# A change to a kernel

A Trainium2 kernel in raw Bass. Each change is traced through the code before it is run; then its result is given, and at the end why.

## The inputs

From the reference program:

~~~python
D_MODEL = 1024
BATCH = 1
SEQ = 512
DEPTH = 1
MIX_WIDTH = D_MODEL
HEAD_DIM = 64
NSA_HEADS = 8
NSA_KV_GROUPS = 2
HEADS_PER_GROUP = NSA_HEADS // NSA_KV_GROUPS
NSA_WIDTH = NSA_HEADS * HEAD_DIM
KV_WIDTH = NSA_KV_GROUPS * HEAD_DIM
CONV_WIDTH = MIX_WIDTH - NSA_WIDTH
CONV_GROUPS = CONV_WIDTH // HEAD_DIM
CONV_K = 3
CMP_STRIDE = 16
CMP_BLOCK = 2 * CMP_STRIDE
CMP_HIDDEN = 128
SLC_BLOCK = 64
SLC_TOPK = 8
WINDOW = 256
Q_BLOCK = 64
FORCE_BONUS = 1.0e4
N_BUCKETS = 32
MAX_DISTANCE = 128
MEM_HEADS = 4
MEM_HEAD_DIM = 64
MEM_WIDTH = MEM_HEADS * MEM_HEAD_DIM
MEM_LEN = 256
FFN_HIDDEN = -(-8 * D_MODEL // (3 * 256)) * 256
RMS_EPS = 1e-6
NEG_INF = -1e30
IN_SIZES = (NSA_WIDTH,) + (KV_WIDTH,) * 6 + (3 * NSA_HEADS,) + (CONV_WIDTH,) * 3
IN_WIDTH = sum(IN_SIZES)
IN_SPLITS = tuple(int(s) for s in np.cumsum(IN_SIZES)[:-1])
CHUNK = 64
LEFT_CHUNKS = 8
A_HEADS = 8
A_HEAD_DIM = 64
A_WIDTH = A_HEADS * A_HEAD_DIM
REL_CLIP = 128
B_HEADS = 4
B_HEAD_DIM = 128
def setup_inputs(seed=0):
    out = dict(first_inputs(seed))
    for name, value in second_inputs(seed + 1).items():
        if name != "x":
            out[name + "_2"] = value
    return out
def setup_inputs(seed=0):
    import zlib
    import numpy as np
    out = dict(_drawn_inputs(seed))
    spreads = {}
    factors = {'b_ada_2': 6.157,
     'norm1_g_2': 8.0,
     'conv_w_2': 4.907,
     'conv_b_2': 64.0,
     'b_igate_2': 64.0,
     'b_fgate_2': 5.329,
     'rel_bias_2': 8.0,
     'mlstm_norm_g_2': 22.005,
     'norm2_g_2': 8.0,
     'final_g_2': 7.875}
    for name, (base, spread) in spreads.items():
        noise = np.random.default_rng([zlib.crc32(name.encode()), seed]).standard_normal(out[name].shape)
        drawn = base * np.exp(spread * noise) if base else spread * noise
        out[name] = __import__('jax').numpy.asarray(drawn.astype(out[name].dtype))
    for name, factor in factors.items():
        out[name] = (out[name] * factor).astype(out[name].dtype)
    return out
~~~

## The kernel

This version passes the check below. Parts that the changes do not touch are left out, as marked.

~~~python
from contextlib import ExitStack
import math
import numpy as np
import concourse.bass as bass
from concourse import mybir
F32 = mybir.dt.float32
F32R = mybir.dt.float32r
U32 = mybir.dt.uint32
ALU = mybir.AluOpType
ACT = mybir.ActivationFunctionType
AX = mybir.AxisListType
P = 128
T = 512
NT = T // P
D = 1024
KD = D // P
NH, HD = 8, 64
NCMP = 31
NM = 256
MH = 4
FH = 2816
KF = FH // P
BH = 4
RING = 4
ARENA = 28400
LINE = 256
PH = 8
TOPK = 16
NE = 128
JB = 8
NB = NE // JB
# ... lines 32 to 38 stand in the diff
XC = 32
CC = PICKS * XC // P
TU = TD - XC
UP_ROWS = CC + PICKS
NEGATED = 8
GR = 7
GC = 6
WS = 4
AS = 4
PS = 4
LAST = 4
EPS = 1e-6
BIG = 1e30
QS = -0.125
SMALL = {}
def small_columns():
    at = 0
    for name, n in [("norm0", 8), ("norm1", 8), ("norm2", 8), ("norm3", 8), ("norm4", 8), ("norm5", 8),
                    ("mem_norm", 8), ("gn_nsa", 4), ("gn_conv", 4), ("conv_w", 12), ("b_ada", 48),
                    ("norm1_2", 8), ("conv_w2", 32), ("conv_b2", 8), ("mlstm_g", 4), ("norm2_2", 8),
                    ("final_g", 8), ("cond", 8), ("pe", 16), ("b_if", 2),
                    ("w2k", 256), ("w2v", 64)]:
        SMALL[name] = (at, n)
        at += n
    return at
N_SMALL = small_columns()
C_ID, C_ONE, C_IOTA, C_SEL, C_TRI, C_ROW = 0, 128, 256, 384, 896, 1024
N_CONST = 1025
def constants():
    c = np.zeros((P, N_CONST), np.float32)
    c[:, C_ID:C_ID + P] = np.eye(P)
    c[:, C_ONE:C_ONE + P] = 1.0
    c[:, C_IOTA:C_IOTA + P] = np.arange(P)
    for h in range(BH):
        c[h, C_SEL + h * P:C_SEL + (h + 1) * P] = 1.0
    s, t = np.meshgrid(np.arange(P), np.arange(P), indexing="ij")
    c[:, C_TRI:C_TRI + P] = np.where(s > t, BIG, 0.0)
    c[:, C_ROW] = np.arange(P) >= 31
    return c
def cols(v):
    return np.reshape(v, (-1, P)).T
def tile_k(w):
    k, n = w.shape
    return w.reshape(k // P, P, n // P, P).transpose(2, 1, 0, 3).reshape(n // P, P, -1)
def padded(tiles):
# ... lines 84 to 166 left out
def build(nc, weights, x_in, mem_in, smalls_in, consts_in, sel_in, win_in, cmp_in, band_in, out):
    ctx = ExitStack()
    with ctx:
        def sb(name, shape, dt=F32):
            return ctx.enter_context(nc.sbuf_tensor(name, shape, dt))
        def sem(name):
            return ctx.enter_context(nc.semaphore(name))
        gates_dram = nc.dram_tensor("gates_spread", (NB, P, TD // GT, JB, GT), F32, kind="Internal").ap()
# ... lines 175 to 197 left out
        arena = sb("arena", [P, ARENA])
        def at(first, *dims):
            n = int(np.prod(dims))
            assert first + n <= ARENA, (first, dims)
            v = arena[:, first:first + n]
            names = " ".join("abcd"[:len(dims)])
            return v if len(dims) == 1 else v.rearrange(
                f"p ({names}) -> p {names}", **{"abcd"[k]: dims[k] for k in range(len(dims))})
# ... lines 206 to 245 left out
        om_split = split("memory_out_split", arena_base, 16832, 2, 2, T)
        ff_gate = at(0, 2, T)
        yF = at(1024, 8, T)
        ff_split = split("hidden_layer_split", arena_base, 5120, 2, KF, T)
        qk2 = at(3520, 8, T)
        cv2 = at(7616, 8, T)
        sig_o = at(11712, 4, T)
        va = at(13760, NT, T)
        vb = at(15808, NT, BH, P + 1)
        bias_band = at(17920, NH, T)
        oa_tok = at(22016, NT, T)
        hb_tok = at(22016, NT, T)
        conv_acc = at(24064, 2, T)
        ya_split = split("ya_split", arena_base, 17920, 2, 4, T)
        yb_split = split("yb_split", arena_base, 24064, 2, 4, T)
        y2_split = split("y2_split", arena_base, 3520, 2, 8, T)
        gate_ab = at(0, 4, T)
        whole_weight = at(0, D)
        whole_bias = at(28288, 2)
        rows = at(26112, 4, T)
        WQK_AT = (0, 512, 896, 1152)
        row_f, row_i, row_a, row_b = (rows[0:BH, n, :] for n in range(4))
        tcol = at(28160, 64)
        wdec = sq
        mrow = (rms, full)
        wqk = at(0, 2, 1280)
        wdiag = at(2560, 2, P)
        den = at(28224, 64)
        head_sq = at(2816, NT, P)
        pq = at(0, 16, T)
        s_all = at(8192, NT, 16, P)
        kept = at(8192, NT, 16 * P)
        chosen = kept[:, :, 0:3 * P]
        expd = kept[:, :, 3 * P:4 * P]
        s_top = at(16384, NT, 16, TOPK)
        i_top = at(17408, NT, 16, TOPK).bitcast(U32)
        s_left = at(21056, 8, P)
        keys = at(26176, 2, D)
        cand = at(0, PH, NC)
        cand_left = at(896, PH, NC)
        eqs = at(2048, PH, TOPK, TOPK)
        best = at(4096, PH, TOPK)
        c_top = at(4224, P).bitcast(U32)
        c_bits = at(4352, 4, P).bitcast(U32)
        c_vals = at(4864, 5, P)
# ... lines 291 to 297 stand in the diff
        coef = at(20096, PICKS)
        gathered_rows = at(21056, GR, D)
        hot1 = at(0, HOT, P)
        hot2 = at(2048, HOT, P)
        stage = at(4096, 2, NB, GT * JB)
        act = at(20224, 2, TU)
        few_row_at = at(20928, CC)
        few_dots = at(20960, CC)
        few_wide = at(6144, 2, KD, P)
        few_gelu = at(14848, P)[P - XC:P]
        few_row_of = at(14976, P)[P - XC:P]
        few_rows = at(15104, P)[P - XC:P]
        gblk = at(0, 2, TD // GT, JB * GT)
        act_in = at(8192, AS, TD)
        weighed = at(10240, 2, TD)
        p_split = split("weighted_split", arena_base, 11264, PS, 2, TD)
        peer_tok = at(0, NT, D)
        late_split = split("late_weight_split", h_base, 0, WS, 2, D)
        bank = [ctx.enter_context(nc.psum_tensor(f"bank{n}", [P, T], F32)) for n in range(2)]
        few_x = ctx.enter_context(nc.psum_tensor("bank2_and_3", [P, 2 * T], F32))
        bank += [few_x[:, 0:T], few_x[:, T:2 * T]]
        bank += [ctx.enter_context(nc.psum_tensor(f"bank{n}", [P, T], F32)) for n in range(4, 6)]
        wide = ctx.enter_context(nc.psum_tensor("bank6_and_7", [P, 2 * T], F32))
# ... lines 321 to 327 stand in the diff
        rowmask = const[:, C_ROW:C_ROW + 1]
        def sm(name, k=0, n=1, rows=P):
            a = SMALL[name][0] + k
            return small[0:rows, a:a + n]
        smalls_in_sem = sem("small_vectors_loaded")
        consts_in_sem = sem("consts_loaded")
        zeroed = sem("rms_zeroed_at_first")
        x_loaded = [sem(f"x_loaded{k}") for k in range(KD)]
        rcol_done = sem("token_columns_done")
        rcol_ready = sem("token_columns_ready")
        ff_silu = sem("ff_silu")
        mem_loaded = sem("mem_loaded")
        mem_squared = sem("mem_squares_by_pool")
        bias_loaded = sem("bias_loaded")
        band_loaded = sem("band_loaded")
        tile_loaded = [sem(f"tile_loaded{n}") for n in range(RING)]
        raw_used = sem("whole_tiles_used")
        ada_used = sem("modulation_tiles_used")
        w_high = sem("before_high")
        w_ready = sem("before_split")
        w_used = sem("before_split_used")
        gated_copied = sem("first_gate_tile_times_gain")
        whole_copied = sem("whole_tile_times_gain")
        whole_shifted = sem("whole_tile_times_shift")
        whole_scaled = sem("whole_product_times_root")
        full_ready = sem("full_ready")
        high_ready = sem("high_ready")
        low_ready = sem("low_ready")
        bias_negated = sem("bias_negated")
        sq_ready = sem("square_ready")
        sq_summed = sem("square_summed")
        rstd_ready = sem("rstd_ready")
        normed = sem("normed")
        proj_done = sem("proj_done")
        evac_act = sem("evacuated_by_act")
        evac_dve = sem("evacuated_by_dve")
        act_chain = sem("act_chain")
        dve_chain = sem("dve_chain")
        q_high = sem("late_query_high")
        q_low = sem("late_query_low")
        k_high = sem("key_high")
        k_copied = sem("key_high_in_other_half")
        k_lowered = sem("key_low")
        logits_ready = sem("logits_ready")
        qk_done = sem("qk_done")
# ... lines 373 to 400 left out
        cmp_kv = sem("cmp_kv")
        cmp_done = sem("cmp_done")
        turned = sem("turned")
        mrow_out = sem("mrow_out")
        eps_set = sem("eps_set")
        x3_ready = sem("x3_ready")
        cond_ready = sem("cond_ready")
        ada_done = sem("ada_done")
        mod_ready = sem("modulation_ready")
        conv2_acc = sem("conv2_acc")
        conv2_ready = sem("conv2_ready")
        ones_ready = sem("ones_ready")
        rows_ln = sem("rows_ln")
        rows_m = sem("rows_m")
        rows_exp = sem("rows_exp")
        cols_done = sem("cols_done")
        cols_out = sem("cols_out")
        mrow_done = sem("mrow_done")
        diag_ready = sem("diag_ready")
        decay_ready = sem("decay_ready")
        lqk_done = sem("lqk_done")
        lqk_ready = sem("lqk_ready")
        lpv_done = sem("lpv_done")
        lnum_out = sem("lnum_out")
        hb_sq = sem("hb_square_mean")
        hb_inverse = sem("hb_inverse_rms")
        hb_ready = sem("hb_ready")
        f_row = sem("f_row_taken")
        og_sig = sem("output_gate_sigmoid")
        keys_loaded = sem("keys_loaded")
        score_done = sem("score_done")
        score_out = sem("score_out")
        best_ready = sem("best_ready")
        best_exp = sem("best_exp")
        chosen_ready = sem("chosen_ready")
        chosen_turned = sem("chosen_turned")
        chosen_out = sem("chosen_out")
        rows_ready = sem("rows_of_picks_ready")
        x_rows = sem("x_rows_in_bank")
        few_spread = sem("x_of_few_tokens_by_group")
        few_moved = sem("rows_and_dots_of_few_tokens_moved")
        gathered = [sem(f"rows_gathered{n}") for n in range(GR)]
        gather_used = sem("gathered_rows_used")
        dots_gelu = sem("dots_gelu")
        acc_copied = sem("gathered_sum_copied")
# ... lines 446 to 452 stand in the diff
        stored = [sem("gates_stored0"), sem("gates_stored1")]
        g_loaded = [sem("gates_loaded0"), sem("gates_loaded1")]
        w_hi_ready = sem("w_hi_ready")
        w_lo_ready = sem("w_lo_ready")
        w_lo_odd = sem("w_lo_of_odd_late_tiles_ready")
        expert_done = sem("expert_tile_done")
        gelu_ready = sem("gelu_ready")
        act_stored = [sem(f"act_stored{n}") for n in range(2)]
        act_loaded = [sem(f"act_loaded{n}") for n in range(AS)]
        weighed_ready = sem("weighed_ready")
        p_hi_ready = sem("p_hi_ready")
        p_lo_ready = sem("p_lo_ready")
        out_stored = sem("out_stored")
        PROJ = [("qk", "V" * 8, "0123"), ("conv", "V" * 12, "01"), ("vtok", "A" * 4, "2345"), ("w_out", "A" * 8, "01"),
                ("mk", "A" * 2, "01"), ("mv", "A" * 2, "23"), ("mq", "V" * 2, "01"), ("mo", "A" * 8, "01"),
                ("ffn", "VF" * KF, "2" + "10" * (KF - 1) + "1"), ("wd", "A" * 8, "01"),
                ("cv2", "A" * 8, "21010101"), ("if", "A", "01"), ("vb", "A" * 4, "2345"), ("va", "A" * 4, "2345"),
                ("og", "A" * 4, "67"), ("qk2", "A" * 8, "67"), ("branch", "AAVV" * KD, "0123"),
                ("w_out2", "V" * 8, "01"), ("pq", "A" * 16, "2101010101010101")]
        last_tile = {"vtok": lambda n: 3, "mv": lambda n: 1, "mo": lambda n: n // 4, "wd": lambda n: 3 * n + 2,
                     "ffn": lambda n: n - 1, "cv2": lambda n: n - 1, "pq": lambda n: n - 1,
                     "va": lambda n: 3, "vb": lambda n: 3, "branch": lambda n: n // 4 * 3 + (0, 1, 2, 2)[n % 4]}
        first, takers, bank_of, tile_of, tiles_ = {}, "", [], [], 0
        for name, who, banks in PROJ:
            first[name] = len(takers)
            takers += who
            bank_of += [int(banks[n % len(banks)]) for n in range(len(who))]
            tile_of += [tiles_ + last_tile.get(name, lambda n: n)(n) for n in range(len(who))]
            tiles_ = tile_of[-1] + 1
        assert tiles_ == KINDS.count("S")
        WHOLE = ("cv2", "pq")
        whole_at = [n for n, kind in enumerate(KINDS) if kind == "R"][-len(WHOLE):]
        gated_at = [n for n, kind in enumerate(KINDS) if kind == "R"][-len(WHOLE) - 1]
        last_job = {tile: j for j, tile in enumerate(tile_of) if j not in [first[name] for name in ("ffn",) + WHOLE]}
        def taken(j):
            who = takers[j]
            if who == "F":
                return full_ready, full_base["ff"] + takers[:j + 1].count(who)
            return (evac_act if who == "A" else evac_dve), takers[:j + 1].count(who)
        NORMS = [8, 4, 1, 8, 8, 8, 8, 8, 8, 8, 8]
        norm_base = [sum(NORMS[:n]) for n in range(len(NORMS) + 1)]
        SPLITS = [(0, 8), (1, 4), (2, 8), (4, 8), ("om", 2), (6, 8), ("ff", KF), (8, 8), ("yb", 4),
                  ("ya", 4), ("y2", 8), (9, 8)]
        split_base, at_ = {}, 0
        for name, n in SPLITS:
# ... lines 498 to 526 left out
        def wait(eng, semaphore, value):
            if not isinstance(value, int) or value > 0:
                eng.wait_ge(semaphore, value)
# ... lines 530 to 543 left out
        BATCHES = TD // HB
        FIRST_SPREAD = 56
        SPREAD_DOTS = TOP_DOTS + BATCHES * 3 // 2
        UP_DOTS = SPREAD_DOTS + 20
# ... lines 548 to 550 left out
        def dots_by(e):
            return min(UP_DOTS + e // 2 * 8 // 3, UP_ROWS)
# ... lines 553 to 555 left out
        def gather_after(j):
# ... lines 557 to 563 left out
            if n < UP_DOTS:
# ... lines 565 to 576 left out
        def _(sp):
            def load(n, slot):
                sp.dma_start(ring[:, slot, :], weights[n]).then_inc(tile_loaded[slot], 16)
# ... lines 580 to 587 left out
            for n in range(2, BEFORE):
                if n >= RING:
                    sp.wait_ge(*freed(n - RING))
                if n == BEFORE - 16:
                    sp.wait_ge(proj_done, first["w_out2"] + 1)
                    for half in range(2):
                        sp.dma_start(keys[:, half, :], weights[n_tiles - 2 + half]).then_inc(keys_loaded, 16)
# ... lines 595 to 601 left out
            def act_back(e):
                wait(sp, weighed_ready, e - AS + 1)
                sp.dma_start(act_in[:, e % AS, 0:TU], acts_dram[e]).then_inc(act_loaded[e % AS], 16)
            def gates(b, c):
                wait(sp, weighed_ready, (b - 1) * JB)
                groups = slice(c * (TD // GT // GC), (c + 1) * (TD // GT // GC))
                sp.dma_start(gblk[:, b % 2, groups], gates_dram[b][:, groups].rearrange("p g j t -> p g (j t)")).then_inc(g_loaded[b % 2], 16)
            for e in range(RING):
                tile(e)
            for e in range(NE):
                if e == FIRST_SPREAD + BATCHES + 4:
                    for n in range(2):
                        sp.wait_ge(stored[n], 16 * (TD // GT // 2))
                    sp.wait_ge(hot_used, TD)
# ... lines 616 to 650 left out
        def _(pool):
# ... lines 652 to 670 left out
            half = [slice(g * HD, (g + 1) * HD) for g in range(2)]
            def attention_parts():
                pool.wait_ge(logits_ready, U_WIN + 18)
                pool.wait_ge(proj_done, first["vtok"] + NT)
                for g in range(2):
                    nc.gpsimd.tensor_copy(k_twice[half[g], g, :], qk[half[g], 6, :]).then_inc(k_high, 1)
                    pool.wait_ge(k_high, g + 1)
                for n in range(NH):
                    g, m = n % 2, n // 2
                    nc.gpsimd.tensor_copy(q_split[half[g], m + 4 * g, :], qk[half[g], m, 2 * P:T]).then_inc(q_high, 1)
                    pool.wait_ge(q_high, n + 1)
                for g in range(2):
                    nc.gpsimd.tensor_tensor(k_low[half[g], :], qk[half[g], 6, :], k_twice[half[g], g, :],
# ... lines 684 to 730 left out
            def gather(j):
# ... lines 732 to 735 left out
                wait(pool, gather_used, j - GR + 1)
# ... lines 737 to 751 left out
        def _(act_e):
# ... lines 753 to 767 left out
            def root(idx, width, free=T):
                act_e.wait_ge(sq_summed, norm_base[idx + 1])
                wait(act_e, normed, plain_norms[idx])
                wait(act_e, low_ready, splits_before(idx))
# ... lines 772 to 808 left out
            split_tiles = [n for n, kind in enumerate(KINDS) if kind == "S"]
# ... lines 810 to 840 left out
            def softmax(u0, units, blocks, col, after=None, begun=0):
                for pair in range(units // 2 + 1):
                    for half in range(2):
                        i = 2 * pair + half
# ... lines 845 to 876 left out
            for kv in range(2):
# ... lines 878 to 884 left out
                else:
                    a.activation(hid_four[:, :, :, 0:NCMP], hidden_[:, 0:2].unsqueeze(2).to_broadcast([P, 2, 4, NCMP]),
# ... lines 887 to 936 left out
            def square_rows(t):
                act_e.wait_ge(head_out, G_SEL + t + 1)
                wait(act_e, o_square, t)
# ... lines 940 to 1115 left out
            weight_high(first["branch"] + 2, ahead=0)
            highs("ya", ya_split)
            for m in range(KD):
                j = first["branch"] + 4 * m
                for g in range(2):
                    jg = j + g
                    weight_high(jg)
                    act_e.wait_ge(proj_done, jg + 1)
                    wait(act_e, full_ready, full_base["y2"] + m if m else 0)
                    a.activation(gate_ab[:, g, :], bank[bank_of[jg]][:, :], ACT.Sigmoid).then_inc(evac_act, 1)
                    if g == 0 and m:
                        high("y2", m - 1, y2_split[:, 0, m - 1, :])
            weight_high(first["w_out2"], ahead=0)
            high("y2", KD - 1, y2_split[:, 0, KD - 1, :])
            log_exp_table()
            for k in range(KD):
                weight_high(first["w_out2"] + k)
                if k == KD - 1:
                    weight_high(first["pq"] + 1)
                act_e.wait_ge(*taken(first["w_out2"] + k))
                square(9, k, lambda k: xT[:, k, :])
            root(9, D)
            highs(9, h_split, shift=lambda k: mod[:, 24 + k:25 + k])
            def take_scores(m):
                act_e.wait_ge(score_done, m + 1)
                a.activation(s_all[:, :, m, :], bank[2 + m % 4].rearrange("p (a b) -> p a b", a=NT),
                             ACT.Copy).then_inc(score_out, 1)
            for m in range(16):
                if m == 0:
                    take_whole(1, pq[:, 0, :])
                else:
                    take(first["pq"] + m, pq[:, m, :])
                if m:
                    take_scores(m - 1)
            take_scores(15)
            def split_high(e):
                n = BEFORE + e
                act_e.wait_ge(tile_loaded[n % RING], 16 * (n // RING + 1))
                if e < NE + 2:
                    wait(act_e, expert_done, e - 1)
                else:
                    act_e.wait_ge(expert_done, max(NE, e - WS + 1))
                a.activation(split_of(e)[:, 0, :], ring[:, n % RING, :], ACT.Copy).then_inc(w_hi_ready, 1)
            def gelu(e):
                act_e.wait_ge(expert_done, e + 1)
# ... lines 1161 to 1177 stand in the diff
            split_high(1)
            def weighted_high(e):
                act_e.wait_ge(weighed_ready, e + 1)
                if e >= PS:
                    act_e.wait_ge(expert_done, NE + e - PS + 1)
                a.activation(p_split[:, e % PS, 0, :], weighed[:, e % 2, :], ACT.Copy).then_inc(p_hi_ready, 1)
            for e in range(NE):
                split_high(e + 2)
                gelu(e)
                if e == 0:
                    act_e.wait_ge(low_ready, split_base[9] + KD)
                    for part in range(2):
                        a.activation(few_wide[:, part].rearrange("p k (t g) -> p k t g", t=XC),
                                     h_split[:, part, :, T - XC:T].bitcast(F32).unsqueeze(3).to_broadcast(
                                         [P, KD, XC, P // XC]), ACT.Copy).then_inc(few_spread, 1)
                if e in (NE - 4, NE - 3):
                    weighted_high(e - (NE - 4))
                if e == FIRST_SPREAD - 4:
                    act_e.wait_ge(few_moved, 64)
                    a.activation(few_gelu, few_gelu, ACT.Gelu_apprx_tanh).then_inc(dots_gelu, 1)
                if e == FIRST_SPREAD - 3:
                    act_e.wait_ge(best_ready, 1)
                    a.activation(expd, expd, ACT.Exp).then_inc(best_exp, 1)
                if 0 <= e - FIRST_SPREAD < BATCHES:
                    for n in range(2):
                        stage_gates(2 * (e - FIRST_SPREAD) + n)
            for e in range(NE):
                if 0 < e < NE - 1:
                    split_high(NE + e + 1)
                if e == AXPY_FROM - 1:
                    act_e.wait_ge(gather_used, UP_ROWS)
                    a.activation(dots, dots, ACT.Gelu_apprx_tanh).then_inc(dots_gelu, 1)
                if 0 < e < NE - 1:
                    weighted_high(e + 1)
            log_exp_table()
            act_e.wait_ge(gather_used, UP_ROWS + PICKS)
            a.activation(peer_tok[:, 0, :], wide[:, :], ACT.Copy).then_inc(acc_copied, 1)
            for c in range(2):
                if c == 0:
                    act_e.wait_ge(half_done, NE)
                else:
                    act_e.wait_ge(expert_done, 2 * NE)
                for t in range(ND):
                    a.activation(peer_tok[:, 1 + t, c * T:(c + 1) * T], bank[OUT_BANK[c][t]][:, :],
                                 ACT.Copy).then_inc(peer_copied, 1)
# ... lines 1223 to 1227 left out
        def _(dve):
# ... lines 1229 to 1240 left out
            def value(name, k, make, free=T):
                n = split_base[name] + k
                wait(dve, low_ready, n - 1)
# ... lines 1244 to 1258 left out
            def norm(idx, src, dst, gain, free=T, shift=None, add=False):
                dve.wait_ge(rstd_ready, idx + 1)
                if idx in split_base:
                    def one(k, out_):
                        return v.scalar_tensor_tensor(out=out_, in0=src(k), scalar=gain(k), in1=rstd[:, 0:free],
                                                      op0=ALU.mult, op1=ALU.mult)
                    split_all(idx, one, dst, free, shift)
                    return
                for k in range(NORMS[idx]):
                    one = v.scalar_tensor_tensor(out=src(k) if add else dst(k), in0=src(k), scalar=gain(k),
                                                 in1=rstd[:, 0:free], op0=ALU.mult, op1=ALU.mult)
                    if add:
                        link(one)
                        v.tensor_tensor(dst(k), dst(k), src(k), ALU.add).then_inc(normed, 1)
                    else:
                        one.then_inc(normed, 1)
            def times_gain(tile_, gain, done):
                dve.wait_ge(tile_loaded[tile_ % RING], 16 * (tile_ // RING + 1))
                by_chunk = lambda w: w.rearrange("p (k m) -> p k m", k=KD)
                v.tensor_tensor(by_chunk(whole_weight), by_chunk(ring[:, tile_ % RING, :]),
                                gain.unsqueeze(2).to_broadcast([P, KD, P]), ALU.mult).then_inc(done, 1)
# ... lines 1280 to 1312 left out
            def leave(group, heads, col, where, gate=None, adds=None, scaled=False):
# ... lines 1314 to 1320 left out
                elif gate is not None:
                    by = rgate[:, col:col + heads]
                    link(v.tensor_tensor(by, rrec[:, col:col + heads], gate, ALU.mult))
                by = by.unsqueeze(2).to_broadcast([P, heads, HD])
# ... lines 1325 to 1364 left out
            for kv in range(2):
                v.tensor_copy(pairs[:, kv, :, 2, :].rearrange("p j (n e) -> p j n e", e=2),
                              sm("pe", 0, 16).rearrange("p (j e) -> p j e", e=2).unsqueeze(2).to_broadcast(
# ... lines 1368 to 1403 left out
            def window_out(t):
# ... lines 1405 to 1409 left out
                leave(G_WIN + t, NH, NH * t, o_heads(t), gate=gsig[:, t, 2:24:3])
            half = [slice(g * HD, (g + 1) * HD) for g in range(2)]
            def keys_in_other_half():
                dve.wait_ge(k_high, 2)
                for g in range(2):
                    v.tensor_copy(k_twice[half[1 - g], g, :], k_twice[half[g], g, :]).then_inc(k_copied, 1)
            def query_low(n):
                g, m = n % 2, n // 2
                dve.wait_ge(q_high, n + 1)
                v.tensor_tensor(q_split[half[1 - g], m + 4 * g, :], qk[half[g], m, 2 * P:T],
                                q_split[half[g], m + 4 * g, :], ALU.subtract).then_inc(q_low, 1)
# ... lines 1421 to 1430 left out
            for t in range(NT):
# ... lines 1432 to 1437 left out
                v.tensor_tensor(x, x, low_.unsqueeze(2).to_broadcast([P, NH, 32]),
# ... lines 1439 to 1453 left out
            def selected_out(t):
                leave(G_SEL + t, NH, 32 + NH * t, o_heads(t), gate=gsig[:, t, 1:24:3], adds=G_CMP + t)
# ... lines 1456 to 1493 left out
            def ada_tile(c):
# ... lines 1495 to 1500 left out
                if c % KD == 0:
                    wait(dve, ada_done, c // KD)
# ... lines 1503 to 1540 left out
            for k in range(8):
# ... lines 1542 to 1547 left out
                for d in range(1, 4):
                    one = v.scalar_tensor_tensor(out=y[:, d:T], in0=u[:, 0:T - d],
                                                 scalar=sm("conv_w2", 8 * (3 - d) + k), in1=y[:, d:T],
                                                 op0=ALU.mult, op1=ALU.add)
                    if d < 3:
                        link(one)
                    else:
                        one.then_inc(conv2_acc, 1)
# ... lines 1556 to 1573 left out
            def head_scaled(h):
                dve.wait_ge(hb_inverse, h + 1)
                mine = hb_tok[:, :, h * P:(h + 1) * P]
                v.tensor_tensor(mine, mine, den[:, 16 + 4 * h:20 + 4 * h].unsqueeze(2).to_broadcast([P, NT, P]),
# ... lines 1578 to 1656 left out
            def each(n, op):
                for g in range(n):
                    one = op(g)
                link(one)
# ... lines 1661 to 1668 left out
            def dots_to(n):
                while dotted[0] < n:
                    dot(dotted[0])
                    dotted[0] += 1
            def between(t):
                if dotted[0] < TOP_DOTS // ND * SEARCH_ORDER.index(t):
                    dots_to(dotted[0] + 1)
# ... lines 1676 to 1687 left out
            steps = bank[5][:, 0:TOPK].unsqueeze(1).to_broadcast(by_pick)
            by_head = lambda a: a.rearrange("p (h k) -> p h k", h=PH)
            for t in SEARCH_ORDER:
                tops = s_top[:, t].rearrange("p (h b) k -> p h b k", b=2)
                for lo, hi, c0, width in ((0, 4, 0, 16), (4, 16, 64, 4)):
                    shape = [P, PH, hi - lo, width]
                    one = v.tensor_tensor(cand[:, :, c0:c0 + (hi - lo) * width].rearrange("p h (a b) -> p h a b", b=width),
                                          tops[:, :, 0, lo:hi].unsqueeze(3).to_broadcast(shape),
                                          tops[:, :, 1, 0:width].unsqueeze(2).to_broadcast(shape), ALU.add)
                link(one)
# ... lines 1698 to 1709 left out
                v.tensor_tensor(by_head(expd[:, t]), best, best[:, :, 0:1].to_broadcast([P, PH, TOPK]), ALU.subtract)
# ... lines 1711 to 1723 left out
                link(v.tensor_tensor(rank[:, 1], rank[:, 1], c_vals[:, 3], ALU.add))
                between(t)
                found = bank[5][:, P:3 * P].rearrange("p (h b k) -> p h b k", h=PH, b=2)
                for half in range(2):
                    link(v.tensor_tensor(eqs.rearrange("p h k a -> p (h k) a"),
                                         rank[:, half].unsqueeze(2).to_broadcast(by_pick), steps, ALU.is_equal))
                    between(t)
                    link(v.tensor_tensor(eqs, eqs, found[:, :, half, :].unsqueeze(2).to_broadcast([P, PH, TOPK, TOPK]),
                                         ALU.mult))
                    between(t)
                    one = v.tensor_reduce(chosen[:, t, half * P:(half + 1) * P],
                                          eqs.rearrange("p h k a -> p (h k) a"), AX.X, ALU.add)
                    if t == SEARCH_ORDER[-1] and half:
                        one.then_inc(best_ready, 1)
                    else:
                        link(one)
                    between(t)
                if t == 0:
                    for n, base in enumerate((BEFORE + 2 * NE, BEFORE + NE)):
                        link(v.tensor_scalar(row_of[:, n, :], chosen[:, 0, P:2 * P], float(P), float(base * P),
                                             ALU.mult, ALU.add))
                        link(v.tensor_tensor(row_of[:, n, :], row_of[:, n, :], chosen[:, 0, 0:P], ALU.add))
                    v.tensor_copy(row_at, row_of).then_inc(rows_ready, 1)
                if t == SEARCH_ORDER[0]:
                    link(v.tensor_scalar(few_row_of, chosen[P - XC:P, t, P:2 * P], float(P), float((BEFORE + 2 * NE) * P),
                                         ALU.mult, ALU.add))
                    link(v.tensor_tensor(few_row_of, few_row_of, chosen[P - XC:P, t, 0:P], ALU.add))
                    v.tensor_copy(few_rows.bitcast(U32), few_row_of).then_inc(rows_ready, 1)
            dots_to(TOP_DOTS)
            dve.wait_ge(best_exp, 1)
            for t in range(NT):
                one = v.tensor_reduce(gsum[:, 0, t, :], by_head(expd[:, t]), AX.X, ALU.add)
            link(one)
            link(v.reciprocal(gsum[:, 1], gsum[:, 0]))
            for t in range(NT):
                gates_ = chosen[:, t, 2 * P:3 * P] if t else gate0
                one = v.tensor_tensor(by_head(gates_), by_head(expd[:, t]),
                                      gsum[:, 1, t, :].unsqueeze(2).to_broadcast([P, PH, TOPK]), ALU.mult)
                if t in (1, 2):
                    one.then_inc(chosen_ready, 1)
                else:
                    link(one)
                if t == SEARCH_ORDER[0]:
                    dve.wait_ge(dots_gelu, 1)
# ... lines 1768 to 1789 stand in the diff
            def axpy(j):
                n = UP_ROWS + j
                dve.wait_ge(gathered[n % GR], 16 * (n // GR + 1))
                rows_ = gathered_rows[:, n % GR, :]
                if j == 0:
                    v.tensor_scalar(wide[:, :], rows_, coef[:, 0:1], None, ALU.mult).then_inc(gather_used, 1)
                    return
                dve.wait_ge(gather_used, n)
                v.scalar_tensor_tensor(out=wide[:, :], in0=rows_, scalar=coef[:, j:j + 1], in1=wide[:, :],
                                       op0=ALU.mult, op1=ALU.add).then_inc(gather_used, 1)
            def weigh(e):
                b, j = divmod(e, JB)
                if j == 0:
                    dve.wait_ge(g_loaded[b % 2], 16 * GC * (b // 2 + 1))
                dve.wait_ge(act_loaded[e % AS], 16 * (e // AS + 1))
                wait(dve, p_lo_ready, e - 1)
                by_group = lambda x: x.rearrange("p (g t) -> p g t", t=GT)
                v.tensor_tensor(by_group(weighed[:, e % 2, :]), by_group(act_in[:, e % AS, :]),
                                gblk[:, b % 2, :, j * GT:(j + 1) * GT], ALU.mult).then_inc(weighed_ready, 1)
            def weighted_low(e):
                dve.wait_ge(p_hi_ready, e + 1)
                v.tensor_tensor(p_split[:, e % PS, 1, :], weighed[:, e % 2, :], p_split[:, e % PS, 0, :],
                                ALU.subtract).then_inc(p_lo_ready, 1)
            def odd_low(e):
                dve.wait_ge(w_hi_ready, e + 1)
                w = split_of(e)
                v.tensor_tensor(w[:, 1, :], ring[:, (BEFORE + e) % RING, :], w[:, 0, :],
                                ALU.subtract).then_inc(w_lo_odd, 1)
            weigh(0)
            weigh(1)
            weighted_low(0)
            odd_low(NE + 1)
            weighted_low(1)
            summed = 0
            for e in range(2, NE, 2):
                dve.wait_ge(w_hi_ready, NE + e + 1)
                if e == AXPY_FROM:
                    dve.wait_ge(dots_gelu, 2)
                    link(v.tensor_tensor(coef, dots, gate0, ALU.mult))
                dots_to(dots_by(e))
                while summed < axpys_by(e):
                    axpy(summed)
                    summed += 1
                weigh(e)
                weigh(e + 1)
                weighted_low(e)
                weighted_low(e + 1)
# ... lines 1837 to 1845 left out
        def _(pe):
# ... lines 1847 to 1974 left out
            def attend(u0, g0, units, per, q, k, blocks, head, vals, before_turn=None, begun=0, busy=(0, 0),
# ... lines 1976 to 2001 left out
                for pair in range(units // 2 + 2):
# ... lines 2003 to 2012 left out
                    for half in range(2):
                        if pair >= 2:
                            values(2 * (pair - 2) + half)
                        if (2 if after_turn else 1) <= pair <= units // 2:
                            turn_prob(2 * (pair - 1) + half)
# ... lines 2018 to 2055 left out
            for kv in range(2):
# ... lines 2057 to 2059 left out
                for half in range(2):
                    w = weight()
                    for j in range(8):
                        last = product(bank[6 - kv][:, 0:3 * NCMP], w[:, j * P:(j + 1) * P],
                                       pairs[:, kv, j, :, half:half + NCMP],
                                       start=(half == j == 0), stop=(half == 1 and j == 7), last=(half == 1 and j == 7))
# ... lines 2066 to 2212 left out
            for half in range(2):
                w = weight()
                for m in range(4):
                    project(tile_chunks(w, om_split, 2, 2 * m), ready=after_split("om") if half == m == 0 else None)
                    if m == 3:
                        release(1)
                    if half or m:
                        square_sum(5, 4 * half + m - 1)
# ... lines 2221 to 2291 left out
            def m_row(h):
                wait(pe, mrow_out, h - 1)
# ... lines 2294 to 2379 left out
            def scores(m):
                pe.wait_ge(*taken(first["pq"] + m))
                wait(pe, score_out, m - 3)
                for t in range(NT):
                    last = product(bank[2 + m % 4][:, t * P:(t + 1) * P], pq[:, m, t * P:(t + 1) * P],
                                   keys[:, m // 8, m % 8 * P:(m % 8 + 1) * P], start=True, stop=True, last=(t == NT - 1))
                last.then_inc(score_done, 1)
            for m in range(1, 16):
                w = weight()
                project(tile_chunks(w, h_split), ready=after_split(9) if m == 1 else None)
                release(1)
                if m == 1:
                    pe.wait_ge(keys_loaded, 32)
                scores(m - 1)
            scores(15)
            for k in range(KD):
                for part in range(2):
                    last = mm(wide[:, k * P:(k + 1) * P], h_split[:, part, k, 0:P].bitcast(F32), ident,
                              start=(part == 0), stop=(part == 1))
            last.then_inc(x_rows, 1)
            def up(e):
                wait(pe, gelu_ready, e - 1)
                pe.wait_ge(w_lo_ready, e + 1)
                for k in range(KD):
                    w = [w_split[:, e % 2, part, k * P:(k + 1) * P] for part in range(2)]
                    x = [h_split[:, part, k, P:P + TU] for part in range(2)]
                    last = products(bank[e % 2][:, 0:TU], w, x, k == 0, k == KD - 1)
                last.then_inc(expert_done, 1)
            def spread(n):
                wait(pe, staged, n - 2)
                if n % (HB // 4) == 0:
                    pe.wait_ge(hot_ready, n * 4 // HB + 1)
                for t in range(4 * n, 4 * n + 4):
                    mm(bank[2 + n % 3][:, (t % 4) * P:(t % 4 + 1) * P], hot1[:, t % HOT, :], hot2[:, t % HOT, :],
                       start=True, stop=True).then_inc(hot_used, 1)
            for e in range(NE):
                up(e)
                if e == 2:
                    pe.wait_ge(few_spread, 2)
                    pe.wait_ge(score_out, 16)
                    for k in range(KD):
                        for part in range(2):
                            last = mm(few_x[:, k * P:(k + 1) * P], few_wide[:, part, k, :], ident, start=(part == 0),
                                      stop=(part == 1))
                    last.then_inc(x_rows, 1)
# ... lines 2425 to 2431 stand in the diff
            def down(e, c):
                pe.wait_ge(*low_made(NE + e))
                pe.wait_ge(p_lo_ready, e + 1)
                w = [split_of(NE + e)[:, part, c * T:(c + 1) * T] for part in range(2)]
                for t in range(ND):
                    if e == 0 and c == 1 and t == 1:
                        pe.wait_ge(gelu_ready, NE)
                    p = [p_split[:, e % PS, part, t * P:(t + 1) * P] for part in range(2)]
                    last = products(bank[OUT_BANK[c][t]][:, :], p, w, e == 0, e == NE - 1)
                last.then_inc(*((expert_done, 1) if c else (half_done, 1)))
            def turn_out(k):
                if k % 4 == 0:
                    pe.wait_ge(peer_copied, 3 + 3 * (k // 4))
                if k >= 2:
                    pe.wait_ge(x3_ready, k - 1)
                for t in range(NT):
                    last = nc.tensor.transpose(bank[2 + k % 2][:, t * P:(t + 1) * P], peer_tok[:, t, k * P:(k + 1) * P], ident)
                last.then_inc(peer_turned, 1)
            pe.wait_ge(staged, TD // 4)
            for e in range(NE - LAST):
                down(e, 0)
                down(e, 1)
            for e in range(NE - LAST, NE):
                down(e, 0)
            for e in range(NE - LAST, NE):
                down(e, 1)
                n = e - (NE - LAST)
                if n == 0:
                    pe.wait_ge(acc_copied, 1)
                    turn_out(0)
                    turn_out(1)
                elif n == 1:
                    turn_out(2)
                    turn_out(3)
            pe.wait_ge(sq_summed, norm_base[10] + 3)
            pe.wait_ge(rstd_ready, 10)
            mm(bank[7][:, :], ones, square_sum_in(10), start=True, stop=False).then_inc(sq_summed, 1)
            for k in range(4, KD):
                turn_out(k)
                if k >= 6:
                    square_sum(10, k - 2)
            square_sum(10, KD - 2)
            square_sum(10, KD - 1)
def kernel(**inputs):
    import numpy as _np
# ... lines 2477 to 2497 left out
~~~

## The check

Each version is built for the chip and then run in the instruction-level simulator with its race detector on. The run must end, and the outputs must be finite and agree with the reference within bounds. A version can fail by a data race, a semaphore race, a deadlock, NaN or inf, wrong values, a read of memory that it has not written, or a refusal by the build. The simulator fills memory that was never written with NaN and refuses most reads of bytes that still belong to an earlier tile. The race detector takes semaphore waits and drains, with what follows from them, as order. Queue order serves between TensorE's matmuls and transposes, except in the row-tile case below; on another engine it does not order a compute instruction's write after an earlier compute instruction's read, whatever the distance. It also counts as data races, when nothing orders them, two engines on one PSUM bank and 32-partition quadrant, reads included; two matmuls from different row tiles of one tiling mode into one bank and quadrant; and two Pool instructions in which different Q7 cores both read or both write the same 16 partitions, the cores being counted from each operand's start partition. A wait on an engine's compute instruction covers its earlier compute instructions. Most reads of SBUF or PSUM bytes last written under another tensor's name are refused, padding included.

## Change 1, to the kernel above

~~~diff
--- before.py
+++ after.py
@@ -32,7 +32,7 @@
 TD = T - P
 ND = NT - 1
 NC = 112
-GT = 16
+GT = 32
 HOT = 16
 HB = 8
 PICKS = 128
@@ -291,7 +291,7 @@
         rank = at(5504, 2, P)
         row_of = at(5760, 2, PICKS)
         gsum = at(6016, 2, NT, PH)
-        chosenT = at(18432, 2, TD)
+        chosenT = at(18432, 3, TD)
         row_at = at(19584, 2, PICKS).bitcast(U32)
         dots = at(19840, PICKS)
         gate0 = at(19968, PICKS)
@@ -321,7 +321,6 @@
         bank += [wide[:, 0:T], wide[:, T:2 * T]]
         OUT_BANK = ((2, 3, 4), (5, 0, 1))
         HEAD_BANK = (4, 5, 2, 3)
-        gate_row = bank[5][:, P:P + TD]
         ident = const[:, C_ID:C_ID + P]
         ones = const[:, C_ONE:C_ONE + P]
         iota = const[:, C_IOTA:C_IOTA + P]
@@ -446,7 +445,6 @@
         half_done = sem("first_half_done")
         peer_copied = sem("peer_out_copied")
         peer_turned = sem("peer_out_turned")
-        column_ready = sem("one_hot_column_ready")
         hot_ready = sem("one_hot_batch_ready")
         hot_used = sem("hot_used")
         staged = sem("staged")
@@ -1161,17 +1159,17 @@
                 wait(act_e, act_stored[e % 2], 16 * (e // 2))
                 a.activation(act[:, e % 2, :], bank[e % 2][:, 0:TU], ACT.Gelu_apprx_tanh).then_inc(gelu_ready, 1)
             def stage_gates(n):
-                half, q = n // 4 % 2, n % 4
+                half, q = n // (GT // 4) % 2, n % (GT // 4)
                 act_e.wait_ge(hot_used, 4 * n + 4)
                 if q == 0:
-                    wait(act_e, stored[half], 16 * (n // 8))
+                    wait(act_e, stored[half], 16 * (n // (GT // 2)))
                 a.activation(
                     stage[:, half].rearrange("p b (j t) -> p (b j) t", t=GT)[:, :, 4 * q:4 * q + 4],
                     bank[2 + n % 3][:, :].rearrange("p (t k) -> p k t", t=4), ACT.Copy).then_inc(staged, 1)
-                if q == 3:
+                if q == GT // 4 - 1:
                     act_e.wait_ge(staged, n + 1)
                     act_e.dma_start(
-                        gates_dram.rearrange("b p g j t -> p b g (j t)")[:, :, n // 4, :],
+                        gates_dram.rearrange("b p g j t -> p b g (j t)")[:, :, n // (GT // 4), :],
                         stage[:, half]).then_inc(stored[half], 16)
             act_e.wait_ge(w_used, KINDS.count("S"))
             split_high(0)
@@ -1768,22 +1766,20 @@
                     v.tensor_tensor(gates_[P - XC:P], gates_[P - XC:P], few_gelu, ALU.mult).then_inc(chosen_ready, 1)
             for t in range(ND):
                 dve.wait_ge(chosen_turned, t + 1)
-                v.tensor_copy(gate_row[:, t * P:(t + 1) * P], bank[2 + t][:, 2 * P:3 * P]).then_inc(chosen_out, 1)
                 v.tensor_copy(chosenT[:, :, t * P:(t + 1) * P],
-                              bank[2 + t][:, 0:2 * P].rearrange("p (a b) -> p a b", a=2)).then_inc(chosen_out, 1)
-            dve.wait_ge(chosen_out, 2 * ND)
+                              bank[2 + t][:, 0:3 * P].rearrange("p (a b) -> p a b", a=3)).then_inc(chosen_out, 1)
+            dve.wait_ge(chosen_out, ND)
             whole_batch = [P, HB, P]
             places = bank[5][:, 0:P].unsqueeze(1).to_broadcast(whole_batch)
             for batch in range(BATCHES):
                 slot = slice(batch % 2 * HB, (batch % 2 + 1) * HB)
-                row, column, gate = (x[:, batch * HB:(batch + 1) * HB].unsqueeze(2).to_broadcast(whole_batch)
-                                     for x in (chosenT[:, 0], chosenT[:, 1], gate_row))
+                row = chosenT[:, 0, batch * HB:(batch + 1) * HB].unsqueeze(2).to_broadcast(whole_batch)
                 wait(dve, hot_used, HB * (batch - 1))
-                wait(dve, hot_ready, batch - 1)
-                v.tensor_tensor(hot2[:, slot, :], places, column, ALU.is_equal).then_inc(column_ready, 1)
                 v.tensor_tensor(hot1[:, slot, :], places, row, ALU.is_equal)
-                dve.wait_ge(column_ready, batch + 1)
-                v.tensor_tensor(hot2[:, slot, :], hot2[:, slot, :], gate, ALU.mult).then_inc(hot_ready, 1)
+                for t in range(batch * HB, (batch + 1) * HB):
+                    one = v.tensor_scalar(hot2[:, t % HOT, :], bank[5][:, 0:P], chosenT[:, 1, t:t + 1],
+                                          chosenT[:, 2, t:t + 1], ALU.is_equal, ALU.mult)
+                one.then_inc(hot_ready, 1)
                 dots_to(TOP_DOTS + (batch + 1) * 3 // 2)
             link(v.memset(act_in[:, :, TU:TD], 1.0))
             dots_to(UP_DOTS)
@@ -2425,7 +2421,7 @@
                 if e == FIRST_SPREAD - 1:
                     for t in range(ND):
                         turn_chosen(t)
-                    pe.wait_ge(chosen_out, 2 * ND)
+                    pe.wait_ge(chosen_out, ND)
                 if 0 <= e - FIRST_SPREAD < BATCHES:
                     for n in range(2):
                         spread(2 * (e - FIRST_SPREAD) + n)
~~~

### Trace

1. Hunks in order.
 - `GT` goes 16 → 32. This resizes `gates_dram`, `stage` and `gblk`, and the `stored` counts.
 - `chosenT` gains a third plane in the arena.
 - `gate_row` (PSUM bank 5, columns 128 to 511) is removed.
 - The semaphore `column_ready` is removed.
 - `stage_gates` gets new half, quarter, wait and DMA indices, all from `GT`.
 - DVE makes one copy per token tile into `chosenT`, so `chosen_out` ends at 3. `hot2` is now made by eight `tensor_scalar` per batch with two pointer scalars.
 - PE waits for `chosen_out` at `ND`.

2. Sizes for `GT`. TD = 384 and ND = 3, so TD // GT = 12. `gates_dram` is (16, 128, 12, 8, 32).
 `gblk = at(0, 2, TD // GT, JB * GT)` is 2·12·256 = 6144 columns, as 2·24·128 was.
 With GC = 6 each `gates` DMA moves 12 // 6 = 2 groups, and six of them meet `16 * GC * (b // 2 + 1)`.
 `weigh` views 384 columns as 12 groups of 32 and takes `j * GT:(j + 1) * GT`, which ends at 256. These shapes close.

3. Indices of `stage_gates`, n = 0 to 95.
 - n = 0: half 0, q 0, no wait on `stored`. n = 7: q 7, store to group 0.
 - n = 8: half 1. n = 16: half 0 again, waiting for `stored[0]` at 16, which is one store.
 - n = 47: half 47 // 8 % 2 = 1, q 7, group 5.
 - n = 88 to 95: 11 % 2 gives half 1, and group 11 is stored after n = 95.
 Each half gets six stores. SP waits `16 * (TD // GT // 2)` = 96 on each, so the counts agree. The DMA operands are both [128, 16, 256]. ACT waits for its own `staged` at n + 1 before the store, which covers all eight copies.

4. `chosenT = at(18432, 3, TD)` now ends at 18432 + 1152 = 19584, exactly where `row_at` starts. Among the printed arena names for this phase none lies in 19200 to 19584; `i_top` ends at 18432.
 The copy reads `bank[2 + t][:, 0:3 * P]` as three planes of 128 into `chosenT[:, :, t * P:(t + 1) * P]`, shape [128, 3, 128] on both sides. The removed line read the gate from columns 2P to 3P of the same bank after the same `chosen_turned` wait, so those columns are written.
 The count is one increment for each of three tiles. DVE and PE both wait for 3, so that closes.

5. Is the new `hot2` instruction legal and ordered? It has one PSUM tensor input, `bank[5][:, 0:P]`, and two [128, 1] fp32 SBUF scalars of one dtype. The Trainium skill's page on DVE scalar operands requires two pointer scalars to share a dtype, and they do. The value is equality times gate, as before.
 `dve.wait_ge(chosen_out, ND)` covers the scalars' writer.
 Slots: batch 0 uses tokens 0 to 7 in `t % HOT` 0 to 7, batch 1 uses 8 to 15, and batch 2 uses 0 to 7 again after `hot_used` reaches 8. Batch 47 waits for 368, the uses through batch 45, and writes slots 8 to 15.
 The removed `hot_ready` wait ordered DVE's rewrite after its older write. PE's `hot_used` follows `hot_ready` of that older batch, so the order remains. The single increment sits on the last of the eight `hot2` writes, and a wait on it covers the earlier ones, `hot1` included.

6. Bank 5 during the spread. DVE reads columns 0 to 127. `spread` writes banks 2 + n % 3, that is 2, 3 and 4, and `up` writes banks 0 and 1. ACT reads 0 to 4. No printed second engine enters bank 5 here. For banks 2 to 4, the first `spread` comes after PE's wait for all three copies.

7. Bytes of `stage`. `stage = at(4096, 2, NB, GT * JB)` was 2·16·128 = 4096 columns, 4096 to 8192. It is now 2·16·256 = 8192 columns, 4096 to 12288. Half 0 is 4096 to 8192 and half 1 is 8192 to 12288. The region 8192 to 12288 is new to `stage` and has other tenants:
 - `kept` tiles t = 0 and 1: `chosen` at 8192 and 10240, `expd` at 8576 and 10624;
 - `act_in = at(8192, AS, TD)`, 8192 to 9728;
 - `weighed`, 10240 to 11008;
 - the start of `p_split`, from 11264.

8. Are `chosen` and `expd` still live when ACT first writes half 1 at n = 8? That write waits for `hot_used` at 36. `hot_used` needs `hot_ready`, which needs `chosen_out`, which needs PE's transposes of the chosen tiles. DVE's reads of `expd` for the gates precede those in DVE's stream: the t = 0 product is linked, the t = 1 product increments `chosen_ready`, and the `chosen_out` copies follow. ACT's own Exp is behind `best_exp`. The early tenants are dead by then. `few_gelu` and its neighbours start at 14848, beyond 12288.

9. Is `act_in` still unused when half 1 is live? After the batch loop DVE runs `link(v.memset(act_in[:, :, TU:TD], 1.0))`. TU = 384 − 32 = 352, so the memset writes columns 8544–8575, 8928–8959, 9312–9343 and 9696–9727. All lie inside `stage` half 1.
 By step 3, half 1 is the half used for n = 88 to 95, the last group.

10. What does DVE wait for before that memset? In batch 47 it waits for `hot_used` at 8·46 = 368. Token 368 ends n = 91, so n = 92 to 95 need not have been multiplied, let alone staged. After `hot_ready` at 48, the only item is `dots_to(TOP_DOTS + 72)`, the same number as SPREAD_DOTS, and then the memset.
 ACT meanwhile must still perform `stage_gates(94)` and `(95)`, which wait for `hot_used` at 380 and 384. Those depend on the very `hot_ready` DVE just gave. ACT then issues the store of half 1, read by DMA until `stored[1]` reaches 96.
 The printed DVE lines between loop and memset hold no wait on `staged` or `stored`. The order reached through `hot_used` 368 ends at PE's matmuls, not at ACT's copies.

11. Could another path order them? SP waits for `stored`, at e = FIRST_SPREAD + BATCHES + 4 = 108, and that guards SP's own later loads into `gblk`. DVE's first wait on those loads is `g_loaded` in `weigh(0)`, after the memset.
 The bodies of `dot` and `gather_after` are left out, and an unseen wait there could add order. Nothing printed suggests that dots through number SPREAD_DOTS wait for the final store. Those after TOP_DOTS run interleaved with the batches.
 In the earlier layout `stage` ended at 8192, so the memset needed no such wait.

12. Consequence in values: a memset before ACT's last copies is overwritten by gates, so `act_in[:, :, 352:384]` no longer holds 1.0 for the last 32 tokens. A memset after them but before the DMA puts 1.0 into the stored gates. Either is wrong data, but the unordered pair of accesses is met first.

13. Remaining places. Later `act_in`, `weighed` and `p_split` writes come after `weigh(0)`'s `g_loaded` wait or after loads whose placement is left out. SP's wait on both `stored` counts covers the printed ones. `few_wide`, 6144 to 8192, already lay under `stage`, and its PE reads at e = 2 are long past at e = 56.

14. Weighing: the index arithmetic, the semaphore counts and the fused one-hot close. The doubled `stage` now covers `act_in`, and DVE's memset of its tail columns is unordered with ACT's last half-1 copies and with the store DMA's read. The forecast is a data race in SBUF, with wrong values behind it. The residual doubt is an unseen wait in the dot code.

Verdict before the run: it fails with a data race (chance of passing: 4 in 100).

### Result

The version failed with a data race.

~~~text
RaceCondition: Single-core race (core 0)
WRITE(arena) without proper synchronization with prior op WRITE(arena) which is Activation instruction #1127, but this WRITE is only synchronized with Activation instructions through #1126.
Prior Instruction I-6658 : ACT Activation wait:S[hot_used]>=360 out=[dt.float32@arena_set+8196:[[28400, 128], [32, 128], [1, 4]]] in=[dt.float32@bank4_set:[[512, 128], [1, 128], [128, 4]], 0, 1, 0] func=ActivationFunctionType.Copy  update:S[staged]++1
Current Instruction I-10812 : DVE Memset out=[dt.float32@arena_set+8544:[[28400, 128], [384, 4], [1, 32]]] mode=Const constant=1065353216  update:S[dve_chain]++1
~~~

## Trying a fix

Steps 9 and 10 found it. The Activation write at 8196, `hot_used` 360, is copy n = 89 into half 1; the DVE memset starts at 8544. `spread(91)` waits only for `staged` 89, n = 0 to 88. Half 1 must leave `act_in`.

~~~diff
--- before.py
+++ after.py
@@ -300,5 +300,5 @@
         hot1 = at(0, HOT, P)
         hot2 = at(2048, HOT, P)
-        stage = at(4096, 2, NB, GT * JB)
+        stage = at(4096, 2, 2 * NB, GT * JB)[:, :, 0:NB]
         act = at(20224, 2, TU)
         few_row_at = at(20928, CC)
~~~

Half 0 stays at 4096 to 8192 and half 1 moves to 12288 to 16384, clear of `act_in` and `weighed`; the view ends at 20480. Tenants of `kept` and the few-token names are finished before n = 8. `p_split`, to 14336, is written after `weigh(0)`, which follows SP's `stored` waits. Shapes and counts stay. The risk is a left-out user of 14336 to 16384 or of `few_rows`, so passing is likely, not certain. Chance of passing: 86 in 100.

The patched version passed the check.

The run confirms that with half 1 at 12288 to 16384 no race remains; the patched version was not run on a chip. The patch cures the fault, adds no wait and keeps the whole change. "Half 1 must leave `act_in`" is too strong: a DVE wait for `stored[1]` at 96 before the memset would also order it, because ACT issues that last store only after its last copy. "The view ends at 20480" holds before the slice; the sliced view ends at 16384. Where `gates` is called is left out, so the `p_split` order was partly a guess.

## Why change 1 failed

The deciding rule, from the check and the message, is that only waits and drains, with what follows from them, order two engines' writes to the same bytes. Before the change the layout protected these lines: `stage` ended at 8192, where `act_in` starts. The Trainium skill's architecture overview calls unsynced access by two engines a real hazard, so a chip could store 1.0 as gates or lose the ones (not run).

The trace in hindsight. Steps 7, 9 and 10 decided it: doubled `stage`, memset columns inside half 1, no wait on `staged` or `stored` in DVE's printed lines before the memset.

Step 10 is false where it says the order through `hot_used` 368 "ends at PE's matmuls, not at ACT's copies". `spread(91)` waits for `staged` 89, so copies through n = 88 are ordered; the unordered ones are 89 to 95.

Step 11 left a doubt on the unprinted `dot` and `gather_after`; the result settles that nothing there orders copy 89. The store's DMA read, named in steps 10 and 14, lay open in the same way; in the patched version it reads 12288 to 16384 and no longer meets the memset. The wrong values of step 12 were not shown by any run.

To carry over. When a constant enlarges a buffer at a fixed arena offset, list every other user of the newly covered columns, memsets of tails included. Check that waits order the earlier users before the first copy into those columns, and the later users after the last copy into them and the last store out of them; one wait for that store can cover both. Otherwise place the buffer clear of them.
